# A change to a kernel

A Trainium2 kernel in Tile for eight cores. Each change is traced through the code before it is run; then its result is given, and at the end why.

## The inputs

From the reference program:

~~~python
D_MODEL = 1024
BATCH = 1
SEQ = 2048
DEPTH = 1
GRID_W = 64
CTX_LEN = 256
N_MIXERS = 2
N_A_LAYERS = (DEPTH + N_MIXERS - 1) // N_MIXERS
N_B_LAYERS = DEPTH // N_MIXERS
EPS = 1e-6
HG_EXPAND = 128
HG_HEADS = D_MODEL // HG_EXPAND
HG_DK = HG_EXPAND
HG_DV = D_MODEL // HG_HEADS
HG_F = HG_HEADS * HG_DK
CHUNK = 64
D_RNN = D_MODEL
LRU_BLOCKS = 4
LRU_BW = D_RNN // LRU_BLOCKS
LRU_CONV_W = 4
LRU_C = 8.0
D_FF = 2816
FFN_CONV_W = 3
kernel_name = "hybrid_hgrn2_rglru_convffn_prefix_dit"
_drawn_inputs = setup_float32
def setup_float32(seed: int = 0) -> dict:
    key = jax.random.key(0)
    ks = iter(jax.random.split(key, 32))
    nrm = lambda shape, s: jax.random.normal(next(ks), shape, jnp.float32) * s
    D = D_MODEL
    a0 = jax.random.uniform(next(ks), (N_B_LAYERS, 2, D_RNN), jnp.float32, 0.9, 0.999)
    sig = a0 ** (1.0 / LRU_C)
    lam = jnp.log(sig) - jnp.log1p(-sig)
    return {
        "x": nrm((BATCH, SEQ, D), 1.0),
        "c": nrm((BATCH, D), 1.0),
        "ctx": nrm((BATCH, CTX_LEN, D), 1.0),
        "c_ctx": nrm((D,), 1.0),
        "w_ada": nrm((DEPTH, D, 6 * D), D ** -0.5),
        "b_ada": nrm((DEPTH, 6 * D), 0.02),
        "norm_g": 1.0 + nrm((DEPTH, 2, D), 0.02),
        "hg_w_in": nrm((N_A_LAYERS, D, 5 * D), D ** -0.5),
        "hg_lb_logits": nrm((N_A_LAYERS + 1, 2, HG_F), 0.1),
        "hg_gnorm": 1.0 + nrm((N_A_LAYERS, HG_DV), 0.02),
        "hg_w_out": nrm((N_A_LAYERS, D, D), D ** -0.5),
        "lru_w_in": nrm((N_B_LAYERS, D, 2 * D_RNN), D ** -0.5),
        "lru_conv_w": nrm((N_B_LAYERS, LRU_CONV_W, D_RNN), LRU_CONV_W ** -0.5),
        "lru_conv_b": nrm((N_B_LAYERS, D_RNN), 0.02),
        "lru_wa": nrm((N_B_LAYERS, 2, LRU_BLOCKS, LRU_BW, LRU_BW), LRU_BW ** -0.5),
        "lru_ba": nrm((N_B_LAYERS, 2, D_RNN), 0.02),
        "lru_wx": nrm((N_B_LAYERS, 2, LRU_BLOCKS, LRU_BW, LRU_BW), LRU_BW ** -0.5),
        "lru_bx": nrm((N_B_LAYERS, 2, D_RNN), 0.02),
        "lru_lambda": lam,
        "lru_w_out": nrm((N_B_LAYERS, D_RNN, D), D_RNN ** -0.5),
        "ffn_w_up": nrm((DEPTH, D, 2 * D_FF), D ** -0.5),
        "ffn_conv_w": nrm((DEPTH, FFN_CONV_W, 2 * D_FF), FFN_CONV_W ** -0.5),
        "ffn_conv_b": nrm((DEPTH, 2 * D_FF), 0.02),
        "ffn_w_down": nrm((DEPTH, D_FF, D), D_FF ** -0.5),
        "final_g": 1.0 + nrm((D,), 0.02),
    }
def setup_float32(seed=0):
    import zlib
    import numpy as np
    out = dict(_drawn_inputs(seed))
    spreads = {}
    factors = {'ctx': 8.0,
     'c_ctx': 6.804,
     'norm_g': 3.368,
     'hg_lb_logits': 8.0,
     'hg_gnorm': 4.748,
     'ffn_conv_b': 5.261,
     'final_g': 2.82}
    for name, (base, spread) in spreads.items():
        noise = np.random.default_rng([zlib.crc32(name.encode()), seed]).standard_normal(out[name].shape)
        drawn = base * np.exp(spread * noise) if base else spread * noise
        out[name] = __import__('jax').numpy.asarray(drawn.astype(out[name].dtype))
    for name, factor in factors.items():
        out[name] = (out[name] * factor).astype(out[name].dtype)
    return out
def setup_inputs():
    return {k: jnp.asarray(v).astype(jnp.bfloat16) for k, v in setup_float32(0).items()}
~~~

## The kernel

This version passes the check below. Parts that the changes do not touch are left out, as marked.

~~~python
import numpy as np
from contextlib import ExitStack
from concourse import mybir
import concourse.bass as bass
from concourse.libnrt import PhysicalAddress, get_dma_mask_from_physical
from concourse.replica_groups import logical_to_physical_core_id
from concourse.masks import make_identity
AF = mybir.ActivationFunctionType
ALU = mybir.AluOpType
F32 = mybir.dt.float32
BF = mybir.dt.bfloat16
U16 = mybir.dt.uint16
D = 1024
KT = 8
NB = 4
C = 64
FF = 2816
NF = 22
EPS = 1e-6
GROUPS = [list(range(8))]
O_WOUT = 0
O_Q0 = 16384
O_OSRC = 40960
O_XT = 49280
O_HB = 53440
O_HC = 78016
O_WIN = 90304
O_Q1 = 53440
O_Q2 = 78016
O_ST = 100544
O_Q3 = 100544
O_WDN = 121024
O_TMP = 159424
O_WADA = 188448
O_H2 = 166080
O_AV = 170240
O_LAT = 40960
O_CT = 189760
FG = [(0, 6), (6, 6), (12, 5), (17, 5)]
BO = (0, -1, 1, 2, 3)
LNEXP = "natural_log_exp_and_others"
def input_shard_spec():
    return {}
def kernel(tc, ins, outs):
    nc = tc.nc
    pe, act, dve, pool, sp = nc.tensor, nc.scalar, nc.vector, nc.gpsimd, nc.sync
    out = outs[0]
    es = ExitStack()
    with es:
        def spool(name, bufs=1, **kw):
            return es.enter_context(tc.sbuf_pool(name=name, bufs=bufs, **kw))
# ... lines 52 to 54 left out
        class Reg:
            def __init__(self, base):
                self.o = base
            def tile(self, shape, dt, name):
                n = 1
                for q in shape[1:]:
                    n *= q
                n *= 2 if dt in (BF, U16) else 4
                n = (n + 31) // 32 * 32
                t = mp.tile(shape, dt, name=name, offset=self.o, bufs=1, tag=name)
                self.o += n
                return t
        class Rot:
            def __init__(self, base, specs, bufs=2):
                self.m, self.nb = {}, {}
                for nm, nb, *bf in specs:
                    self.m[nm] = (base, nb)
                    self.nb[nm] = bf[0] if bf else bufs
                    base += nb * self.nb[nm]
                self.end = base
            def tile(self, shape, dt, name, tag=None):
                o, nb = self.m[tag or name]
                return mp.tile(shape, dt, name=name, offset=o, bufs=self.nb[tag or name],
                               tag="rot_" + (tag or name))
        ident = cst.tile([128, 128], BF, name="ident")
        make_identity(nc, ident[:])
        ones = cst.tile([128, 128], BF, name="ones")
        pool.memset(ones[:], 1.0)
        epst = cst.tile([128, 1], F32, name="epst")
        pool.memset(epst[:], EPS)
        half = cst.tile([128, 1], F32, name="half")
        pool.memset(half[:], -0.5)
        DDPOOL = True
# ... lines 88 to 92 left out
        xt = ep.tile([128, 2, D], BF, name="xt")
# ... lines 94 to 97 left out
        vc = cst.tile([16, 128], BF, name="vc")
        act.dma_start(out=vc[0:8, :], in_=ins["c"].rearrange("o (k p) -> (o k) p", p=128))
        act.dma_start(out=vc[8:16, :], in_=ins["c_ctx"].rearrange("(k p) -> k p", p=128))
        wada = epw.tile([128, KT, 256], BF, name="wada")
        wadb = epw.tile([128, KT, 512], BF, name="wadb")
        wada_v = ins["w_ada"][0].rearrange("(k p) n -> p k n", p=128)
        act.dma_start(out=wada[:], in_=wada_v[:, :, bass.ds(apid * 256, 256)])
        ct = ep.tile([32, D], BF, name="ct")
        sp.dma_start(out=ct[:], in_=ins["ctx"][0].rearrange("(r t) d -> r t d", r=8)[bass.ds(pid, 1), :, :]
                     .rearrange("o t d -> (o t) d"))
        win = wr.tile([128, KT, 5, 128], BF, name="win")
        win_v = ins["hg_w_in"][0].rearrange("(k p) (s h n) -> s p k h n", p=128, s=5, h=8)
        def load_win(s):
            return sp.dma_start(out=win[:, :, s, :],
                                in_=win_v[s][:, :, bass.ds(pid, 1), :].rearrange("p k o n -> p k (o n)"))
        load_win(1)
        load_win(2)
        v1 = cst.tile([80, 128], BF, name="v1")
        sp.dma_start(out=v1[0:16, :], in_=ins["norm_g"][0].rearrange("s (k p) -> (s k) p", p=128))
        sp.dma_start(out=v1[16:64, :], in_=ins["b_ada"].rearrange("o (k p) -> (o k) p", p=128))
        sp.dma_start(out=v1[68:69, :], in_=ins["hg_gnorm"][:, :])
        load_win(3)
        lbv = ins["hg_lb_logits"].rearrange("a e (h p) -> h (a e) p", p=128)
        sp.dma_start(out=v1[64:68, :], in_=lbv[bass.ds(pid, 1), :, :].rearrange("o a p -> (o a) p"))
        ps_es = ExitStack()
        pp = ps_es.enter_context(tc.psum_pool(name="pp", bufs=1))
        def after(dmas, inst):
            for d_ in dmas:
                tc.add_manual_dep(d_.ins, inst.ins.name,
                                  mybir.DependencyInfo(mybir.DependencyClass.Sync, mybir.DependencyReason.DATA),
                                  reason="order of the loads")
        act.preload_act_table_set(LNEXP)
        cps = pp.tile([128, 16], BF, name="cps", tag="tp", bufs=1)
        pe.transpose(cps[:], vc[:], ident[0:16, 0:16])
        cf = cst.tile([128, 16], F32, name="cf")
        dve.tensor_copy(out=cf[:], in_=cps[:])
        ce = cst.tile([128, 16], F32, name="ce")
# ... lines 135 to 137 left out
        csil = cst.tile([128, 16], BF, name="csil")
        dve.tensor_tensor(out=csil[:], in0=cf[:], in1=ce[:], op=ALU.mult)
        cs_v = csil[:].rearrange("p (s k) -> p k s", s=2)
        sq = ep.tile([128, D], BF, name="sq")
        sq2 = ep.tile([128, D], BF, name="sq2")
        ss = cst.tile([128, 3], F32, name="ss")
        rs = cst.tile([128, 3], F32, name="rs")
        xs = ep.tile([128, 2, D], BF, name="xs")
        cs = ep.tile([32, D], BF, name="cs")
        hs = ep.tile([128, NB, KT, C], BF, name="hs")
        hcs = ep.tile([128, KT, 32], BF, name="hcs")
        def norm_col(i, n):
            act.activation(out=rs[0:n, i:i + 1], in_=ss[0:n, i:i + 1], func=AF.Ln, scale=1.0 / D, bias=epst[0:n, :])
            act.activation(out=rs[0:n, i:i + 1], in_=rs[0:n, i:i + 1], func=AF.Exp, scale=-0.5)
        for i in range(2):
# ... lines 153 to 159 left out
            t = pp.tile([128, KT, 128], BF, name=f"xps{i}", tag="xp", bufs=1)
# ... lines 161 to 168 left out
        cxps = pp.tile([128, KT, 32], BF, name="cxps", tag="xp", bufs=1)
# ... lines 170 to 172 left out
        vps = pp.tile([128, 80], BF, name="vps", tag="tp", bufs=1)
        pe.transpose(vps[:, 0:69], v1[0:69, :], ident[0:69, 0:69])
        vec = cst.tile([128, 80], F32, name="vec")
        dve.tensor_copy(out=vec[:, 0:69], in_=vps[:, 0:69])
        gainv = vec[:, 68:69]
        msend = cst.tile([128, 6, 2], F32, name="msend")
        mrec1 = cst.tile([128, 8, 2, 2], F32, name="mrec1")
        mrec2 = cst.tile([128, 8, 4, 2], F32, name="mrec2")
        mps = pp.tile([128, 6, 2], F32, name="mps", tag="pj", bufs=4)
# ... lines 182 to 191 left out
        hb = [hp.tile([128, KT, 8, C], BF, name=f"hb{j}") for j in range(3)]
        hc = hp.tile([128, KT, 8, 32], BF, name="hc")
        hb.append(hp.tile([128, KT, 8, C], BF, name="hb3"))
# ... lines 195 to 202 left out
        shb = cst.tile([128, 2, KT], BF, name="shb")
        a1 = cst.tile([128, 2, KT], F32, name="a1")
# ... lines 205 to 209 left out
        after([load_win(s) for s in (0, 4)], a1i)
        after([sp.dma_start(out=wadb[:], in_=wada_v[:, :, bass.ds(pid * 512 + 2048, 512)])], a1i)
        xl = eq.tile([128, 2, D], BF, name="xl")
        sp.dma_start(out=xl[:], in_=ins["x"][0].rearrange("(r i p) d -> r p i d", r=8, p=128)[bass.ds(pid, 1)]
                     .rearrange("o p i d -> p (o i) d"))
        xh = eq.tile([2, D], BF, name="xh")
        sp.dma_start(out=xh[0:1, :], in_=ins["x"][0][bass.ds((pid * 256 + 2047) % 2048, 1), :])
        sp.dma_start(out=xh[1:2, :], in_=ins["x"][0][bass.ds((pid * 256 + 256) % 2048, 1), :])
# ... lines 218 to 221 left out
        hm = cst.tile([128, 2], F32, name="hm")
        after([sp.dma_start(out=hm[:], in_=hmd[bass.ds(pid, 1), :, :].rearrange("o p t -> p (o t)"))], a1i)
        cw = cst.tile([88, 2, 128], BF, name="cw")
        cwv = ins["ffn_conv_w"][0].rearrange("t (m p) -> t m p", p=128)
        after([sp.dma_start(out=cw[0:44, 0, :], in_=cwv[0])], a1i)
        after([sp.dma_start(out=cw[44:88, 0, :], in_=cwv[1])], a1i)
        after([sp.dma_start(out=cw[0:44, 1, :], in_=cwv[2])], a1i)
        after([sp.dma_start(out=cw[44:88, 1, :], in_=ins["ffn_conv_b"][0].rearrange("(m p) -> m p", p=128))], a1i)
        fgb = cst.tile([128, D], BF, name="fgb")
        after([sp.dma_start(out=fgb[:], in_=ins["final_g"][:].partition_broadcast(128))], a1i)
        wout = Reg(O_WOUT).tile([128, KT, D], BF, name="wout")
        wout_v = ins["hg_w_out"][0].rearrange("(k p) n -> p k n", p=128)
        wup_v = ins["ffn_w_up"][0].rearrange("(k p) (s n) -> p s k n", p=128, s=2)
        wupq = [Reg(o).tile([128, 2, KT, n * 128], BF, name=f"wup{i}") for i, (o, (f0, n)) in
                enumerate(zip((O_Q0, O_Q1, O_Q2, O_Q3), FG))]
        wdn = Reg(O_WDN).tile([128, NF, D], BF, name="wdn")
        wdn_v = ins["ffn_w_down"][0].rearrange("(k p) n -> p k n", p=128)
        def load_up(i):
            f0, n = FG[i]
            r = []
            for s_ in range(2):
                for k in range(0, KT, 4):
                    r.append(sp.dma_start(out=wupq[i][:, s_, k:k + 4, :], in_=wup_v[:, s_, k:k + 4, f0 * 128:(f0 + n) * 128]))
            return r
        lm = cst.tile([128, 8], F32, name="lm")
# ... lines 247 to 251 left out
        lb = cst.tile([128, 2], F32, name="lb")
        omlb = cst.tile([128, 2], F32, name="omlb")
        nomlb = cst.tile([128, 2], F32, name="nomlb")
# ... lines 255 to 259 left out
        scm = Reg(O_OSRC + 6144).tile([128, 512], BF, name="scm")
# ... lines 261 to 263 left out
        for d in range(2):
            mt = cst.tile([128, 4, 128], BF, name=f"msk{d}")
# ... lines 266 to 284 left out
        E0 = cst.tile([128, 2, 36], F32, name="E0")
        E1T = cst.tile([128, 2, 36], F32, name="E1T")
        GAM = cst.tile([128, 2, 36], F32, name="GAM")
        vt = [st.tile([128, 2, 128], BF, name="vc_t")] + [st.tile([128, 4, 128], BF, name=f"vt{j}") for j in range(NB)]
        E1 = [[None] * NB for _ in range(2)]
        sbf = st.tile([128, 2, 32, 128], BF, name="sbf")
        sT = [[st.tile([128, 4, 128], BF, name=f"sT{d}{i}") for i in range(2)] for d in range(2)]
        kel = [kelr.tile([128, 512], BF, name=f"kel{d}") for d in range(2)]
# ... lines 293 to 297 left out
        g1 = cst.tile([128, KT], F32, name="g1")
        sh2 = cst.tile([128, KT], F32, name="sh2")
        a2 = cst.tile([128, KT], F32, name="a2")
        g2 = cst.tile([128, KT], F32, name="g2")
        cwt = cst.tile([128, 4, 44], F32, name="cwt")
        xT = Reg(O_XT).tile([128, KT, 258], BF, name="xT")
        g2d = Reg(O_WADA + 4096).tile([128, KT, 128], BF, name="g2d")
        g2b = cst.tile([128, D], BF, name="g2b")
        LT = {}
        def qg_mm():
            bps2 = LT["b"] = pp.tile([128, 8], F32, name="bps2", tag="xp", bufs=1)
            for s, col in ((0, 0), (4, 4)):
                for k in range(KT):
                    pe.matmul(bps2[:, col:col + 1], lhsT=win[:, k, s, :], rhs=shb[:, 0, k:k + 1],
                              start=(k == 0), stop=(k == KT - 1))
        def qg_scale():
            for s, col in ((0, 0), (4, 4)):
                dve.tensor_copy(out=biv[:, col:col + 1], in_=LT["b"][:, col:col + 1])
                for k in range(KT):
                    dve.tensor_scalar(out=win[:, k, s, :], in0=win[:, k, s, :], scalar1=a1[:, 0, k:k + 1], scalar2=None,
                                      op0=ALU.mult)
        def mods_late():
            mps2 = LT["m"] = pp.tile([128, 6, 2], F32, name="mps2", tag="xp", bufs=1)
            for m in range(2, 6):
                for k in range(KT):
                    pe.matmul(mps2[:, m, :], lhsT=wadb[:, k, (m - 2) * 128:(m - 1) * 128], rhs=cs_v[:, k, :],
                              start=(k == 0), stop=(k == KT - 1))
        def mods_send():
            dve.tensor_copy(out=msend[:, 2:6, :], in_=LT["m"][:, 2:6, :])
            with tc.collective(replica_groups=GROUPS, shared_outs=[mrec2[:]], sems=1, stream="m") as cc:
                inc = cc.remote_dma_broadcast_einops(mrec2[:], msend[:, 2:6, :], remote_sem=cc.sems[0],
                                                     repeat="R P M F -> S P R M F")
                cc.wait_inc(cc.sems[0], inc, acquire=[mrec2[:]])
        def g2_vec():
            m2 = mrec2[:].rearrange("p r m s -> p (r m) s")
            dve.tensor_tensor(out=g1[:], in0=m2[:, 0:8, 0], in1=vec[:, 32:40], op=ALU.add)
            dve.tensor_tensor(out=sh2[:], in0=m2[:, 8:16, 0], in1=vec[:, 40:48], op=ALU.add)
            dve.tensor_tensor(out=a2[:], in0=m2[:, 16:24, 0], in1=vec[:, 48:56], op=ALU.add)
            dve.scalar_tensor_tensor(out=a2[:], in0=a2[:], scalar=1.0, in1=vec[:, 8:16], op0=ALU.add, op1=ALU.mult)
            dve.tensor_tensor(out=g2[:], in0=m2[:, 24:32, 0], in1=vec[:, 56:64], op=ALU.add)
            for k in range(KT):
                dve.tensor_scalar(out=g2d[:, k, :], in0=ident[:], scalar1=g2[:, k:k + 1], scalar2=None, op0=ALU.mult)
        def g2_mm(hh):
            t = LT["g", hh] = pp.tile([128, 512], F32, name="g2p", tag="xp", bufs=1)
            pe.matmul(t[:], lhsT=ones[:], rhs=g2d[:, 4 * hh:4 * hh + 4, :], start=True, stop=True)
        def g2_cp(hh):
            dve.tensor_copy(out=g2b[:, hh * 512:hh * 512 + 512], in_=LT["g", hh][:])
        def x_t(i):
            t = LT["x", i] = pp.tile([128, KT, 128], BF, name="xtp", tag="xp", bufs=1)
            for k in range(KT):
                pe.transpose(t[:, k, :], xl[:, i, k * 128:(k + 1) * 128], ident[:])
        def x_tc(i):
            dve.tensor_copy(out=xT[:, :, 1 + 128 * i:129 + 128 * i], in_=LT["x", i][:])
        def x_halo():
            t = LT["h"] = pp.tile([128, KT, 2], BF, name="xtp2", tag="tp", bufs=1)
            for k in range(KT):
                pe.transpose(t[:, k, :], xh[:, k * 128:(k + 1) * 128], ident[0:2, 0:2])
        def x_halo_c():
            dve.tensor_copy(out=xT[:, :, 0:258:257], in_=LT["h"][:])
        def conv_vec(i):
            t = LT["c", i] = pp.tile([128, 88], BF, name="cwp", tag="tp", bufs=1)
            pe.transpose(t[:], cw[:, i, :], ident[0:88, 0:88])
        def conv_vec_c(i):
            dve.tensor_copy(out=cwt[:, 2 * i:2 * i + 2, :].rearrange("p a m -> p (a m)"), in_=LT["c", i][:])
        ms = es.enter_context(ExitStack())
        ms.enter_context(tc.manual_schedule(engines={mybir.EngineType.Activation, mybir.EngineType.PE,
                                                     mybir.EngineType.DVE, mybir.EngineType.Pool}))
        bps = pp.tile([128, 8], F32, name="bps", tag="pj", bufs=4)
        biv = cst.tile([128, 8], F32, name="biv")
        def bias_col(s, which, col):
            for k in range(KT):
                pe.matmul(bps[:, col:col + 1], lhsT=win[:, k, s, :], rhs=shb[:, which, k:k + 1],
                          start=(k == 0), stop=(k == KT - 1))
        wc = Reg(O_OSRC).tile([128, KT, 3, 128], BF, name="wc")
# ... lines 372 to 376 left out
        for k in range(KT):
            act.mul(out=wc[:, k, 0:2, :], in_=win[:, k, 1:3, :], mul=a1[:, 1, k:k + 1])
            dve.tensor_scalar(out=win[:, k, 1:3, :], in0=win[:, k, 1:3, :], scalar1=a1[:, 0, k:k + 1], scalar2=None,
                              op0=ALU.mult)
        vbp = pp.tile([1, 2, 128], F32, name="vbp", tag="tp", bufs=1)
        vbr = cst.tile([1, 2, 128], BF, name="vbr")
# ... lines 383 to 386 left out
        for k in range(KT):
            pool.tensor_scalar(out=wc[:, k, 2, :], in0=win[:, k, 3, :], scalar1=a1[:, 1, k:k + 1], scalar2=0.0,
                               op0=ALU.mult, op1=ALU.add)
            dve.tensor_scalar(out=win[:, k, 3, :], in0=win[:, k, 3, :], scalar1=a1[:, 0, k:k + 1], scalar2=None,
                              op0=ALU.mult)
        after([sp.dma_start(out=wout[:, k:k + 4, :], in_=wout_v[:, k:k + 4, :]) for k in (0, 4)], a1i)
        after(load_up(0), a1i)
        pos = lambda b, d: (0 if d == 0 else 32) if b < 0 else (4 + 8 * b if d == 0 else 8 * b)
        ops = []
        GRP = ((0, -1), (1, 2), (3,))
        NPH = 2 * len(GRP) + 2
        grp_of = {b: i for i, g_ in enumerate(GRP) for b in g_}
        res = {"pj": 4, "tp": 1, "u": 1, "xp": 1, "sg": 6, "kk": 4, "bb": 3, "e2": 2, "kec": 2, "q_": 2, "S0": 5, "S1": 5,
               "ktf": 3}
        class Op:
            def __init__(self, eng, cost, fn, deps=(), acq=None, rel=(), ph=None, ready=0.0, bias=0.0):
                self.eng, self.cost, self.fn, self.deps = eng, cost, fn, [d_ for d_ in deps if d_ is not None]
                self.acq, self.rel, self.ph, self.ready, self.bias = acq, list(rel), ph, ready, bias
                self.readers = 0
                for o in self.rel:
                    o.readers += 1
                self.end = None
                ops.append(self)
        BOL = [(b, d) for b in BO for d in range(2)]
        ARR = {0: 26.0, -1: 27.6, 1: 30.6, 2: 33.6, 3: 36.5}
        T = {}
        M, SGO, KKO, LNO, SCO, DDO, E0O, E2O, EEO, KEO, TPO, KTO = ({} for _ in range(12))
        VO, VCO, UO, GMO = {}, {}, {}, {}
        SB_O = {}
        def w_of(b, d):
            return (lambda k: wc[:, k, d, :]) if b < 0 else (lambda k: win[:, k, 1 + d, :])
        def dims(b):
            n = 256 if b < 0 else 512
            return n, n // C
        def mm512(key, name, w, h, n=512):
            ps = pp.tile([128, 512], F32, name=name, tag="pj", bufs=4)
            for k in range(KT):
                pe.matmul(ps[:, 0:n], lhsT=w(k), rhs=h[:, k, :, :], start=(k == 0), stop=(k == KT - 1))
            T[key] = ps
        def f_m(b, d):
            mm512(("z", b, d), "zps", w_of(b, d), hc if b < 0 else hb[b], dims(b)[0])
        def f_s(b, d):
            n = dims(b)[0]
            sg = T["sg", b, d] = tmp.tile([128, 512], F32, name="sg")
            bc = (5 if b < 0 else 1) + d
            act.activation(out=sg[:, 0:n], in_=T["z", b, d][:, 0:n], func=AF.Sigmoid, bias=biv[:, bc:bc + 1])
        def f_kk(b, d):
            n = dims(b)[0]
            kk = T["kk", b, d] = kkr.tile([128, 512], BF, name="kk")
            pool.tensor_scalar(out=kk[:, 0:n], in0=T["sg", b, d][:, 0:n], scalar1=nomlb[:, d:d + 1],
                               scalar2=omlb[:, d:d + 1], op0=ALU.mult, op1=ALU.add)
        def f_ln(b, d):
            n = dims(b)[0]
            sg = T["sg", b, d]
            act.activation(out=sg[:, 0:n], in_=sg[:, 0:n], func=AF.Ln, scale=omlb[:, d:d + 1], bias=lb[:, d:d + 1])
        def f_scan(b, d):
            n = dims(b)[0]
            lf = T["sg", b, d]
            bb = T["bb", b, d] = tmp.tile([128, 512], F32, name="bb")
            r = slice(None, None, 1 if d == 0 else -1)
            dve.tensor_tensor_scan(out=bb[:, 0:n][:, r], data0=scm[:, 0:n], data1=lf[:, 0:n][:, r], initial=0.0,
                                   op0=ALU.mult, op1=ALU.add)
        def views(b, d):
            n, nch = dims(b)
            ref, last = (C // 2, C - 1) if d == 0 else (C - 1 - C // 2, 0)
            return (T["bb", b, d][:, 0:n].rearrange("p (c t) -> p c t", t=C),
                    T["sg", b, d][:, 0:n].rearrange("p (c t) -> p c t", t=C), ref, last, nch)
        def f_dd(b, d):
            b3, d3, ref, last, nch = views(b, d)
            pool.tensor_tensor(out=d3, in0=b3, in1=b3[:, :, ref:ref + 1].to_broadcast([128, nch, C]), op=ALU.subtract)
        def f_e0(b, d):
            b3, d3, ref, last, nch = views(b, d)
            act.activation(out=E0[:, d, pos(b, d):pos(b, d) + nch], in_=b3[:, :, ref], func=AF.Exp)
        def f_e2(b, d):
            b3, d3, ref, last, nch = views(b, d)
            n = dims(b)[0]
            e2 = T["e2", b, d] = tmp.tile([128, 512], BF, name="e2")
            act.activation(out=e2[:, 0:n], in_=T["sg", b, d][:, 0:n], func=AF.Exp, scale=-1.0)
            act.activation(out=E1T[:, d, pos(b, d):pos(b, d) + nch], in_=d3[:, :, last], func=AF.Exp)
        def f_ee(b, d):
            ee = E1[d][b] = st.tile([128, 512], BF, name=f"qe_{d}_{b}")
            act.activation(out=ee[:], in_=T["sg", b, d][:], func=AF.Exp)
        def f_ke(b, d):
            n = dims(b)[0]
            ke = st.tile([128, 512], BF, name=f"ke_{d}_{b}") if b >= 0 else tmp.tile([128, 256], BF, name="kec")
            dve.tensor_tensor(out=ke[:, 0:n], in0=T["kk", b, d][:, 0:n], in1=T["e2", b, d][:, 0:n], op=ALU.mult)
            T["ke", b, d] = ke
        def f_tp(b, d):
            tp = T["tp", b, d] = pp.tile([128, 4, 128], BF, name="tp", tag="tp", bufs=1)
            for i in range(dims(b)[0] // 128):
                pe.transpose(tp[:, i, :], T["ke", b, d][:, i * 128:(i + 1) * 128], ident[:])
        def f_kt(b, d, eng):
            n4 = dims(b)[0] // 128
            if d == 0:
                kt = mp.tile([128, 4, 128], BF, name=f"kt_{d}_{b}", tag="ktf", bufs=3, offset=ktf)
            else:
                kt = st.tile([128, n4, 128], BF, name=f"kt_{d}_{b}")
            (dve.tensor_copy if eng == "DVE" else act.copy)(out=kt[:, 0:n4, :], in_=T["tp", b, d][:, 0:n4, :])
            T["kt", b, d] = kt
        def f_v(b):
            h = hc if b < 0 else hb[b]
            ps = pp.tile([128, 4, 128], F32, name="vps2", tag="pj", bufs=4)
            g = 4 if b < 0 else 2
            for i in range(dims(b)[0] // 128):
                pe.matmul(ps[:, i, :], lhsT=ones[0:1, :], rhs=vbr[0:1, 1 if b < 0 else 0, :], start=True, stop=False)
                for k in range(KT):
                    w = wc[:, k, 2, :] if b < 0 else win[:, k, 3, :]
                    pe.matmul(ps[:, i, :], lhsT=h[:, k, i * g:(i + 1) * g, :].rearrange("p r t -> p (r t)"), rhs=w,
                              start=False, stop=(k == KT - 1))
            T["v", b] = ps
        def f_vc(b):
            n4 = dims(b)[0] // 128
            act.copy(out=vt[b + 1][:, 0:n4, :], in_=T["v", b][:, 0:n4, :])
        def f_u(b, d):
            ue = pp.tile([128, 4, 128], F32, name="ue", tag="ue")
            uo = pp.tile([128, 4, 128], F32, name="uo", tag="uo")
            kt, v_ = T["kt", b, d], vt[b + 1]
            for i in range(dims(b)[1] // 2):
                pe.matmul(ue[:, i, :], lhsT=kt[0:64, i, :], rhs=v_[0:64, i, :], start=True, stop=True)
                pe.matmul(uo[:, i, :], lhsT=kt[64:128, i, :], rhs=v_[64:128, i, :], start=True, stop=True)
            T["u", b, d] = (ue, uo)
        def f_gam(b, d):
            lo, hi = pos(b, d), pos(b, d) + dims(b)[1]
            step = -1 if d == 0 else 1
            if b < 0:
                lo, hi = (lo + 1, hi) if d == 0 else (lo, hi - 1)
            dve.tensor_tensor(out=GAM[:, d, lo:hi], in0=E0[:, d, lo:hi], in1=E1T[:, d, lo + step:hi + step], op=ALU.mult)
        def f_sbf(b, d, c, eng, prev):
            p = pos(b, d) + c
            step = -1 if d == 0 else 1
            o, i = sbf[:, d, b * 8 + c, :], T["S", prev][:]
            if eng == "Pool":
                pool.tensor_scalar(out=o, in0=i, scalar1=E1T[:, d, p + step:p + step + 1], scalar2=E0[:, d, p:p + 1],
                                   op0=ALU.mult, op1=ALU.mult)
            elif eng == "ACT":
                act.mul(out=o, in_=i, mul=GAM[:, d, p:p + 1])
            else:
                dve.tensor_scalar(out=o, in0=i, scalar1=GAM[:, d, p:p + 1], scalar2=None, op0=ALU.mult)
        def f_st(b, d, c, prev, key):
            u = T["u", b, d][c % 2][:, c // 2, :]
            s2 = T["S", key] = mp.tile([128, 128], F32, name="S", tag=f"S{d}", bufs=5, offset=O_ST + 2560 * d)
            if prev is None:
                dve.tensor_copy(out=s2[:], in_=u)
            else:
                p = pos(b, d) + c
                dve.scalar_tensor_tensor(out=s2[:], in0=T["S", prev][:], scalar=GAM[:, d, p:p + 1], in1=u,
                                         op0=ALU.mult, op1=ALU.add)
        def f_q(b):
            mm512(("q", b), "qps", lambda k: win[:, k, 0, :], hb[b])
        def f_qs(b):
            sg = T["qs", b] = tmp.tile([128, 512], BF, name="sgq", tag="sg")
            act.activation(out=sg[:], in_=T["q", b][:], func=AF.Sigmoid, bias=biv[:, 0:1])
        def f_qq(b):
            q_ = T["q_", b] = tmp.tile([128, 512], BF, name="q_")
            dve.scalar_tensor_tensor(out=q_[:], in0=T["q", b][:], scalar=biv[:, 0:1], in1=T["qs", b][:], op0=ALU.add,
                                     op1=ALU.mult)
        def f_qe(b, d):
            dve.tensor_tensor(out=E1[d][b][:], in0=E1[d][b][:], in1=T["q_", b][:], op=ALU.mult)
        def f_g(b):
            mm512(("g", b), "gps", lambda k: win[:, k, 4, :], hb[b])
        def f_gs(b):
            sg = T["gs", b] = tmp.tile([128, 512], BF, name="sgg", tag="sg")
            act.activation(out=sg[:], in_=T["g", b][:], func=AF.Sigmoid, bias=biv[:, 4:5])
        def f_gg(b):
            g_ = T["gg", b] = st.tile([128, 512], BF, name=f"g_{b}")
            dve.scalar_tensor_tensor(out=g_[:], in0=T["g", b][:], scalar=biv[:, 4:5], in1=T["gs", b][:], op0=ALU.add,
                                     op1=ALU.mult)
        c3 = lambda t_: t_[:].rearrange("p (c t) -> p c t", t=C)
        def f_kel(b, d):
            ea = 0 if d == 0 else 32
            pool.tensor_copy(out=c3(kel[d])[:, :, ea:ea + 32], in_=c3(T["ke", b, d])[:, :, ea:ea + 32])
        def f_sc(b, d):
            sc = T["sc", b, d] = pp.tile([128, 4, 128], F32, name="sc", tag="pj", bufs=4)
            ea, la = (0, 32) if d == 0 else (32, 0)
            ke = T["ke", b, d]
            for i in range(4):
                o3 = sc[:, i, :].rearrange("p (c t) -> p c t", t=C)
                q3 = c3(E1[d][b])[:, 2 * i:2 * i + 2, :]
                pe.matmul(o3[:, :, ea:ea + 32], lhsT=kel[d][:, i * 128:(i + 1) * 128], rhs=q3[:, :, ea:ea + 32],
                          start=True, stop=True)
                pe.matmul(o3[:, :, la:la + 32], lhsT=ke[:, i * 128:(i + 1) * 128], rhs=q3[:, :, la:la + 32],
                          start=True, stop=True)
        def f_mk(b, d, it):
            dve.copy_predicated(out=sT[d][it % 2][:], mask=msk[d][:].bitcast(U16), data=T["sc", b, d][:])
        def f_o(b, it):
            op = T["o", b] = pp.tile([128, 512], F32, name="op", tag="pj", bufs=4)
            for i in range(4):
                sl = op[:, i * 128:(i + 1) * 128]
                pe.matmul(sl, lhsT=vt[b + 1][:, i, :], rhs=sT[0][it % 2][:, i, :], start=True, stop=False)
                pe.matmul(sl, lhsT=vt[b + 1][:, i, :], rhs=sT[1][it % 2][:, i, :], start=False, stop=False)
                for c in (2 * i, 2 * i + 1):
                    for d in range(2):
                        pe.matmul(op[:, c * C:(c + 1) * C], lhsT=sbf[:, d, b * 8 + c, :],
                                  rhs=E1[d][b][:, c * C:(c + 1) * C], start=False, stop=(c % 2 == 1 and d == 1))
        def f_sq(b):
            sq_ = T["osq", b] = tmp.tile([128, 512], BF, name="osq", tag="q_")
            act.activation(out=sq_[:], in_=T["o", b][:], func=AF.Square)
        def f_ms(b):
            m_ = T["ms", b] = pp.tile([128, 512], F32, name="ms", tag="xp", bufs=1)
            pe.matmul(m_[:], lhsT=ones[:], rhs=T["osq", b][:], start=True, stop=True)
        def f_rl(b):
            rr = T["rr", b] = tmp.tile([128, 512], F32, name="orr", tag="bb")
            act.activation(out=rr[:], in_=T["ms", b][:], func=AF.Ln, scale=1.0 / 128, bias=epst[:])
        def f_re(b):
            rb = T["rb", b] = tmp.tile([128, 512], BF, name="orb", tag="e2")
            act.activation(out=rb[:], in_=T["rr", b][:], func=AF.Exp, scale=-0.5)
        def f_gr(b):
            gr = T["gr", b] = kkr.tile([128, 512], BF, name="ogr", tag="kk")
            dve.tensor_tensor(out=gr[:], in0=T["gg", b][:], in1=T["rb", b][:], op=ALU.mult)
        def f_os(b):
            if "osrc" not in T:
                osrc = T["osrc"] = osr.tile([128, 8, 258], BF, name="osrc")
                pool.memset(osrc[:, 0, 0:1], 0.0)
                pool.memset(osrc[:, 7, 257:258], 0.0)
            osrc = T["osrc"]
            dve.scalar_tensor_tensor(out=osrc[:, 2 * b:2 * b + 2, 1:257], in0=T["o", b][:].rearrange("p (s t) -> p s t", s=2),
                                     scalar=gainv, in1=T["gr", b][:].rearrange("p (s t) -> p s t", s=2), op0=ALU.mult,
                                     op1=ALU.mult)
        from functools import partial as P_
        for b, d in BOL:
            hf = 0.5 if b < 0 else 1.0
            gi_ = grp_of[b]
            i = (b, d)
            m = M[i] = Op("PE", 2.0 * hf, P_(f_m, b, d), [M[b_, d_] for b_, d_ in BOL if grp_of[b_] < gi_], acq="pj",
                          ready=ARR[b])
            s = SGO[i] = Op("ACT", .1 + .47 * hf, P_(f_s, b, d), [m], acq="sg", rel=[m], ph=2 * gi_)
            kk = KKO[i] = Op("Pool", .05 + .5 * hf, P_(f_kk, b, d), [s], acq="kk")
            ln = LNO[i] = Op("ACT", .2 + .5 * hf, P_(f_ln, b, d), [s, kk], ph=2 * gi_ + 1)
            sc = SCO[i] = Op("DVE", .05 + 1.08 * hf, P_(f_scan, b, d), [ln], acq="bb")
            dd = DDO[i] = Op("Pool", .05 + 1.1 * hf, P_(f_dd, b, d), [sc], rel=[])
            e0 = E0O[i] = Op("ACT", .1, P_(f_e0, b, d), [sc], rel=[sc], ph=2 * gi_ + 1)
            dd.rel.append(sc)
            sc.readers += 1
            e2 = E2O[i] = Op("ACT", .2 + .44 * hf, P_(f_e2, b, d), [dd], acq="e2", rel=[s], ph=2 * gi_ + 1)
            if b >= 0:
                EEO[i] = Op("ACT", .52, P_(f_ee, b, d), [dd], rel=[s], ph=2 * gi_ + 1)
            ke = KEO[i] = Op("DVE", .08 + .26 * hf, P_(f_ke, b, d), [e2, kk], rel=[kk, e2], acq="kec" if b < 0 else None)
            tp_ = TPO[i] = Op("PE", .27 * hf, P_(f_tp, b, d), [ke], acq="tp", rel=[ke] if b < 0 else [])
            KTO[i] = Op(("ACT", "DVE"), (.5 * hf, .05 + .28 * hf), P_(f_kt, b, d), [tp_], rel=[tp_], acq="ktf" if d == 0 else None)
            if d == 1:
                v = VO[b] = Op("PE", 3.3 * hf, P_(f_v, b), acq="pj", ready=ARR[b])
                VCO[b] = Op("ACT", .48 * hf, P_(f_vc, b), [v], rel=[v])
        qw = Op("PE", .5, qg_mm, [VO[1]], acq="xp")
        qws = [Op("DVE", 2.6, qg_scale, [qw], rel=[qw])]
        def chain(b, d, prev, slot):
            i = (b, d)
            u = UO[i] = Op("PE", .4 if b >= 0 else .2, P_(f_u, b, d), [KTO[i], VCO[b], slot], acq="u",
                           rel=[KTO[i]] if d == 0 else [])
            pb = None if b < 0 else ((b - 1 if b > 0 else -1) if d == 0 else (b + 1 if b < 3 else -1))
            gm = Op("DVE", .08, P_(f_gam, b, d), [E0O[i], E2O[i]] + ([E2O[pb, d]] if pb is not None else []))
            for n_, c in enumerate(range(dims(b)[1]) if d == 0 else range(dims(b)[1] - 1, -1, -1)):
                po = SB_O.get(prev)
                lastc = (b, d, c) in ((NB - 1, 0, 7), (0, 1, 0))
# ... lines 640 to 643 left out
                if b >= 0:
                    SBF_O[b, d].append(Op(("Pool", "ACT", "DVE"), (.42, .3, .2), P_(f_sbf, b, d, c, prev=prev), [gm, po],
                                          rel=[po]))
                prev = key
            return prev
        SBF_O = {(b, d): [] for b in range(NB) for d in range(2)}
        lk = [None, None]
        for b in (-1, 0, 1, 2, 3):
            lk[0] = chain(b, 0, lk[0], None)
        for b in (-1, 3, 2, 1, 0):
            lk[1] = chain(b, 1, lk[1], None)
        QO, QE, GO, GG = {}, {}, {}, {}
        allm = list(M.values())
        for b in (3, 2, 1, 0):
            q = QO[b] = Op("PE", 2.0, P_(f_q, b), allm + qws + list(VCO.values()), acq="pj")
            qs = Op("ACT", .57, P_(f_qs, b), [q], acq="sg", ph=NPH - 2)
            qq = Op("DVE", .66, P_(f_qq, b), [qs], acq="q_", rel=[q, qs])
            for d in range(2):
                QE[b, d] = Op("DVE", .34, P_(f_qe, b, d), [qq, EEO[b, d]], rel=[qq])
        for b in (3, 2, 1, 0):
            g = GO[b] = Op("PE", 2.0, P_(f_g, b), allm + qws + list(VCO.values()), acq="pj")
            gs = Op("ACT", .57, P_(f_gs, b), [g], acq="sg", ph=NPH - 2)
            GG[b] = Op("DVE", .66, P_(f_gg, b), [gs], rel=[g, gs])
        SCR, MK, OO, FIN = {}, {}, {}, {}
        allg = list(GO.values()) + list(QO.values())
        for it, b in enumerate((3, 2, 1, 0)):
            for d in range(2):
                kl = Op("Pool", .34, P_(f_kel, b, d), [KEO[b, d], SCR.get((b + 1, d))])
                sc = SCR[b, d] = Op("PE", .5, P_(f_sc, b, d), [kl, QE[b, d], OO.get(b + 2)], acq="pj")
                MK[b, d] = Op("DVE", .6, P_(f_mk, b, d, it), [sc, OO.get(b + 2)], rel=[sc])
            o = OO[b] = Op("PE", 1.7, P_(f_o, b, it), [MK[b, 0], MK[b, 1], VCO[b]] + SBF_O[b, 0] + SBF_O[b, 1] + allg
                           + list(QE.values()), acq="pj")
            sq_ = Op("ACT", .48, P_(f_sq, b), [o], acq="q_", ph=NPH - 1)
            ms_ = Op("PE", .27, P_(f_ms, b), [sq_], acq="xp", rel=[sq_])
            rl = Op("ACT", .57, P_(f_rl, b), [ms_], acq="bb", rel=[ms_], ph=NPH - 1)
            re = Op("ACT", .52, P_(f_re, b), [rl], acq="e2", rel=[rl], ph=NPH - 1)
            gr = Op("DVE", .34, P_(f_gr, b), [re, GG[b]], acq="kk", rel=[re])
            FIN[b] = Op("DVE", .66, P_(f_os, b), [gr], rel=[gr, o])
        mo = Op("PE", .8, mods_late, acq="xp", bias=100, ready=48.0)
        mod = Op("DVE", .1, mods_send, [mo], rel=[mo], bias=100)
        mod = Op("CC", 7.0, lambda: None, [mod])
        xo = None
        for i in range(2):
            xo = Op("PE", .9, P_(x_t, i), [mo, xo], acq="xp", ready=47.0, bias=-200)
            xo = Op("DVE", .6, P_(x_tc, i), [xo], rel=[xo], bias=-200)
        xo = Op("PE", .3, x_halo, [mo, xo], acq="tp", ready=47.0, bias=-200)
        xo = Op("DVE", .1, x_halo_c, [xo], rel=[xo], bias=-200)
        for i in range(2):
            xo = Op("PE", .1, P_(conv_vec, i), [mo, xo], acq="tp", ready=47.0, bias=-200)
            xo = Op("DVE", .2, P_(conv_vec_c, i), [xo], rel=[xo], bias=-200)
        go = Op("DVE", 1.7, g2_vec, [mod], bias=-300)
        for i in range(2):
            gp = Op("PE", .25, P_(g2_mm, i), [go], acq="xp", bias=-300)
            go = Op("DVE", .6, P_(g2_cp, i), [gp], rel=[gp], bias=-300)
        succ = {o: [] for o in ops}
# ... lines 699 to 705 left out
        def rank(o, memo={}):
            if id(o) not in memo:
                memo[id(o)] = cmin(o) + .12 + max([rank(x) for x in succ[o]], default=0.0)
            return memo[id(o)]
        for o in ops:
            o.pri = rank(o) + o.bias
        now, phase = 25.0, 0
        free = {"PE": 25.0, "ACT": 25.0, "DVE": 25.0, "Pool": 25.0, "CC": 0.0}
        todo = list(ops)
        releases = []
        nph = [sum(1 for o in ops if o.ph == i) for i in range(NPH)]
        LAT = .12
        while todo:
# ... lines 719 to 721 left out
            did = False
            cand = [o for o in todo if o.ready <= now + 1e-9 and all(d_.end is not None and d_.end + LAT <= now + 1e-9
                                                                     for d_ in o.deps)]
            cand.sort(key=lambda o: -o.pri)
            for o in cand:
                engs = o.eng if isinstance(o.eng, tuple) else (o.eng,)
                costs = o.cost if isinstance(o.cost, tuple) else (o.cost,)
                for e_, c_ in zip(engs, costs):
                    if free[e_] > now + 1e-9 or (o.acq and res[o.acq] == 0):
                        continue
                    if o.ph is not None and o.ph != phase:
                        continue
                    if len(engs) > 1:
# ... lines 735 to 746 left out
                    did = True
                    if o.ph is not None:
                        nph[o.ph] -= 1
                        if nph[o.ph] == 0 and phase < NPH - 1:
# ... lines 751 to 755 left out
            if not did:
                nxt = [f for f in free.values() if f > now + 1e-9] + [r[0] for r in releases if r[0] > now + 1e-9]
                nxt += [o.ready for o in todo if o.ready > now + 1e-9]
                nxt += [o.end + LAT for o in ops if o.end is not None and o.end + LAT > now + 1e-9]
                assert nxt, (res, phase, [(o.eng, o.fn.func.__name__, o.fn.args) for o in todo[:30] if hasattr(o.fn, 'func')])
                now = min(nxt)
        wt = pp.tile([128, 512], F32, name="warm0", tag="xp", bufs=1)
# ... lines 763 to 768 left out
        oT = osr.tile([128, 8, 258], BF, name="oT")
# ... lines 770 to 777 left out
        for k in range(0, NF, 4):
            n_ = min(4, NF - k)
            wdl.append(sp.dma_start(out=wdn[:, k:k + n_, :], in_=wdn_v[:, k:k + n_, :]))
        after(wdl, a2a)
        ps_es.close()
        ps_es2 = ExitStack()
        pq = ps_es2.enter_context(tc.psum_pool(name="pq", bufs=1))
        avr = Reg(O_AV)
        ctr = Reg(O_CT)
        latT = avr.tile([128, KT, 258], F32, name="latT")
        sqt = ctr.tile([128, KT, 258], BF, name="sqt")
        r2 = ctr.tile([128, 258], F32, name="r2")
        h2 = Reg(O_H2).tile([128, KT, 258], BF, name="h2")
        identf = cst.tile([128, 128], F32, name="identf")
        dve.tensor_copy(out=identf[:], in_=ident[:])
        lat = Reg(O_LAT).tile([128, 2, D], F32, name="lat")
        av = Reg(O_AV + 8256).tile([128, NF, 256], BF, name="av")
        ft = Rot(O_CT, [("t10", 1024), ("t11", 1024), ("t20", 1024), ("t21", 1024), ("t30", 512), ("t31", 512), ("sl", 512)])
        allr = Reg(O_Q0).tile([128, 2, 2, 8, 512], BF, name="allr")
        UP = {}
        def warm(n_):
            t = pq.tile([128, 512], F32, name="warm", tag="dp", bufs=2)
            for _ in range(n_):
                pe.matmul(t[:], lhsT=ones[:], rhs=wout[:, 0, 0:512], start=True, stop=True)
        def up_new(f, s):
            UP[f, s] = pq.tile([128, 258], F32, name="up", tag="up", bufs=5)
        def up_mm(f, s, k):
            gi = max(i for i in range(4) if FG[i][0] <= f)
            fl = f - FG[gi][0]
            pe.matmul(UP[f, s][:], lhsT=wupq[gi][:, s, k, fl * 128:(fl + 1) * 128], rhs=h2[:, k, :],
                      start=(k == 0), stop=(k == KT - 1))
        def conv(f):
            uu = []
            for s in range(2):
                m = s * NF + f
                up = UP[f, s]
                t1 = ft.tile([128, 256], F32, name="t1", tag=f"t1{s}")
                act.activation(out=t1[:], in_=up[:, 1:257], func=AF.Identity, scale=cwt[:, 1, m:m + 1], bias=cwt[:, 3, m:m + 1])
                t2 = ft.tile([128, 256], F32, name="t2", tag=f"t2{s}")
                dve.scalar_tensor_tensor(out=t2[:], in0=up[:, 0:256], scalar=cwt[:, 0, m:m + 1], in1=t1[:], op0=ALU.mult, op1=ALU.add)
                t3 = ft.tile([128, 256], BF, name="t3", tag=f"t3{s}")
                dve.scalar_tensor_tensor(out=t3[:], in0=up[:, 2:258], scalar=cwt[:, 2, m:m + 1], in1=t2[:], op0=ALU.mult, op1=ALU.add)
                uu.append(t3)
            sl = ft.tile([128, 256], BF, name="sl")
            act.activation(out=sl[:], in_=uu[0][:], func=AF.Silu)
            pool.tensor_tensor(out=av[:, f, :], in0=sl[:], in1=uu[1][:], op=ALU.mult)
        with tc.manual_schedule(engines={mybir.EngineType.PE, mybir.EngineType.Activation, mybir.EngineType.DVE}):
            msp = pq.tile([128, 258], F32, name="msp", tag="mi")
            def ms_mm(m):
                pe.matmul(msp[:], lhsT=ones[:], rhs=sqt[:, m, :], start=(m == 0), stop=(m == KT - 1))
            for m in range(KT):
                yp = pq.tile([128, 258], F32, name="yp", tag="up", bufs=5)
# ... lines 830 to 844 left out
            for m in range(KT):
                hx = mp.tile([128, 258], F32, name="hx", offset=O_CT + 6144, bufs=2)
                dve.scalar_tensor_tensor(out=hx[:], in0=latT[:, m, :], scalar=a2[:, m:m + 1], in1=r2[:],
                                         op0=ALU.mult, op1=ALU.mult)
                act.activation(out=h2[:, m, :], in_=hx[:], func=AF.Identity, bias=sh2[:, m:m + 1])
                pool.tensor_tensor(out=h2[:, m, 0:258:257], in0=h2[:, m, 0:258:257], in1=hm[:], op=ALU.mult)
                for f in range(2):
                    for s in range(2):
                        up_mm(f, s, m)
            conv(0)
            conv(1)
        def lat_tr(i, hh):
            t = pq.tile([128, 4, 128], F32, name="ltp", tag="mi")
            for k in range(4):
                pe.transpose(t[:, k, :], latT[:, hh * 4 + k, 1 + i * 128:129 + i * 128], identf[:])
            act.activation(out=lat[:, i, hh * 512:hh * 512 + 512], in_=t[:].rearrange("p k n -> p (k n)"), func=AF.Copy)
        ms2 = es.enter_context(ExitStack())
        ms2.enter_context(tc.manual_schedule(engines={mybir.EngineType.PE}))
        for f in range(2, NF):
            for s in range(2):
                up_new(f, s)
                for k in range(KT):
                    up_mm(f, s, k)
            conv(f)
            if 7 <= f < 15:
                for i in range(2):
                    pool.memset(allr[:, i, (f - 7) // 4, (f - 7) % 4 * 2:(f - 7) % 4 * 2 + 2, :].bitcast(F32), 0.0)
            if 5 <= f < 9:
                lat_tr((f - 5) // 2, (f - 5) % 2)
        ms2.close()
        l2r = Reg(O_WOUT)
        def to_rank0(i, hh, res):
            dst = allr[:, i, :, :] if hh is None else allr[:, i, hh, :, :]
            with tc.collective(replica_groups=GROUPS, shared_outs=[dst], sems=1, stream=f"o{i}{hh}") as cc:
                for arm in tc.SwitchCoreId([mybir.EngineType.Pool]):
                    r = arm.logical % 8
                    phys = [logical_to_physical_core_id(arm.logical - r + x, arm.node_id_4) for x in range(8)]
                    masks = [get_dma_mask_from_physical(p_, phys[0]) for p_ in phys]
                    home = PhysicalAddress.from_phys(phys[0])
                    cc.remote_dma(dst[:, r, :], res, remote_sem=cc.sems[0], pid=home.pnc, routing_id=home.rid,
                                  dma_engine_mask=masks[r])
                    if r == 0:
                        cc.wait_inc(cc.sems[0], sum(bin(m_).count("1") for m_ in masks), acquire=[dst])
        for i in range(2):
            l2 = l2r.tile([128, D], F32, name=f"l2_{i}")
            junk = l2r.tile([128, D], BF, name=f"junk{i}")
            fs = cst.tile([128, 4], F32, name=f"fs{i}")
            cols = ((0, 512), (512, 1024)) if i == 0 else ((0, 512), (512, 768), (768, 1024))
            for n_, (c0, c1) in enumerate(cols):
                dp = pq.tile([128, 512], F32, name="dp", tag="dp", bufs=2)
# ... lines 895 to 900 left out
            for n_ in range(1, len(cols)):
                pool.tensor_tensor(out=fs[:, 0:1], in0=fs[:, 0:1], in1=fs[:, n_:n_ + 1], op=ALU.add)
            pool.tensor_scalar(out=fs[:, 0:1], in0=fs[:, 0:1], scalar1=1.0 / D, scalar2=EPS, op0=ALU.mult, op1=ALU.add)
            pool.tensor_tensor(out=fs[:, 0:1], in0=fs[:, 0:1], in1=half[:], op=ALU.pow)
            for hh in range(2):
                res = l2r.tile([128, 512], BF, name=f"res{i}{hh}")
                hs_ = slice(hh * 512, hh * 512 + 512)
                dve.scalar_tensor_tensor(out=res[:], in0=l2[:, hs_], scalar=fs[:, 0:1], in1=fgb[:, hs_], op0=ALU.mult, op1=ALU.mult)
                to_rank0(i, hh, res[:])
                sp.dma_start(out=out[0].rearrange("(r i p) d -> i p r d", r=8, p=128)[i][:, :, hs_], in_=allr[:, i, hh])
        ps_es2.close()
~~~

## The check

Each version is built for the chip and then run in the instruction-level simulator with its race detector on. The run must end, and the outputs must be finite and agree with the reference within bounds. A version can fail by a data race, a semaphore race, a deadlock, NaN or inf, wrong values, a read of memory that it has not written, or a refusal by the build. The simulator fills memory that was never written with NaN and refuses most reads of bytes that still belong to an earlier tile. Tile gives a tile its slot at its first write; tiles of one tag take their slots in the order in which the code first writes them, while other ready work may be reordered; a deadlock over slots is found when the kernel is built. The race detector takes semaphore waits and drains, with what follows from them, as order. Queue order serves between TensorE's matmuls and transposes, except in the row-tile case below; on another engine it does not order a compute instruction's write after an earlier compute instruction's read, whatever the distance. It also counts as data races, when nothing orders them, two engines on one PSUM bank and 32-partition quadrant, reads included; two matmuls from different row tiles of one tiling mode into one bank and quadrant; and two Pool instructions in which different Q7 cores both read or both write the same 16 partitions, the cores being counted from each operand's start partition. A wait on an engine's compute instruction covers its earlier compute instructions. Most reads of SBUF or PSUM bytes last written under another tensor's name are refused, padding included.

## Change 1, to the kernel above

~~~diff
--- before.py
+++ after.py
@@ -859,7 +859,7 @@
                 pe.transpose(t[:, k, :], latT[:, hh * 4 + k, 1 + i * 128:129 + i * 128], identf[:])
             act.activation(out=lat[:, i, hh * 512:hh * 512 + 512], in_=t[:].rearrange("p k n -> p (k n)"), func=AF.Copy)
         ms2 = es.enter_context(ExitStack())
-        ms2.enter_context(tc.manual_schedule(engines={mybir.EngineType.PE}))
+        ms2.enter_context(tc.manual_schedule(engines={mybir.EngineType.PE, mybir.EngineType.Pool}))
         for f in range(2, NF):
             for s in range(2):
                 up_new(f, s)
~~~

### Trace

1. The one hunk changes `ms2.enter_context(tc.manual_schedule(...))`: the engine set grows from PE to PE and Pool. No tile, shape, index, tag or bank changes. The Pool instructions traced inside the block are `pool.tensor_tensor(out=av[:, f, :], ...)` in `conv(f)` for f = 2..21, and the two `pool.memset(allr[...])` for f = 7..14. The block ends at `ms2.close()`, so `to_rank0` and the `fs` arithmetic lie outside it.

2. Pool order as now fixed: av(2), ..., av(7), memset(i=0, f=7), memset(i=1, f=7), av(8), memsets for f=8, ..., av(14), memsets for f=14, av(15), ..., av(21). Before the change only PE was held to code order here, so a memset that was not ready could be passed by later `av` products.

3. When can the first memset start? It is the first write of `allr`, so the tile takes its place there. `allr = Reg(O_Q0).tile([128, 2, 2, 8, 512], BF)` has 2·2·8·512 = 16384 elements, 32768 bytes, from 16384 to 49152. `wupq[0]` has 2·8·768 elements, 24576 bytes, from 16384 to 40960. Its last readers are the f = 5 matmuls, since FG[0] is (0, 6). PE runs these before f = 7, so that neighbour closes.

4. The remaining 8192 bytes, 40960 to 49152, need the same test. `O_LAT = 40960`, and `lat = Reg(O_LAT).tile([128, 2, D], F32)` takes 2·1024·4 = 8192 bytes: exactly 40960 to 49152. That is the whole of `allr[:, 1, 1]`. The place belongs to the tile rather than to one slice, so even the memset of `allr[:, 0, 0, 0:2, :]` needs all 32768 bytes.

5. When is `lat` first written and when is it finished? `if 5 <= f < 9: lat_tr(...)` writes it by ScalarE at f = 5, 6, 7 and 8. Its first write precedes the first write of `allr` at f = 7. Could the two coexist without tracking? Then the memsets for f = 11..14 with i = 1 would zero the finished residual, and the version before the change could not agree with the reference. The overlapping tile is therefore waited for: `allr` starts after the last access of `lat`.

6. Where is that last access? The ms2 loop holds no reader of `lat`. The reading lines fall in the left-out part of the final loop, beside `l2` and `dp`. What is printed there fixes the role: `dp` accumulates in PSUM, `l2` is the D-wide float32 row that `res` scales, and `lat` is the transposed residual for it. The down projection contracts over FF = 22·128, so `dp` needs av(0) to av(21). The exact residual instruction is unseen; a residual sum in `l2` must follow `dp`.

7. Is there a way round for the products? `av` is written only in `conv`, by Pool. av(8) now stands behind memset(f=7). The chain is: memset(f=7) waits for the release of `lat`; that waits for its read with `dp`; `dp` waits for av(8)..av(21); these wait behind memset(f=7) on Pool. The cycle closes.

8. Do the other engines stall as well, or could they finish and break it? `sl`, `t30` and `t31` have two buffers each. With av(8) stuck, conv(8) and conv(9) fill both; conv(10) cannot obtain `sl` or `t3`. The `up` tag has five buffers, so PE stops soon after, unable to accumulate f = 21. Even a `lat` reader independent of `av` would have to be hidden in the left-out lines; nothing printed provides it. PE did reach f = 8, so the writes of `lat` themselves are not what blocks.

9. Was the earlier order free of this? With Pool unpinned, av(8)..av(21) go ahead, `dp` and `l2` complete for both i, `lat` is released, and the memsets then run before the transfers that write `allr`. The `fs` operations for i = 1 do not read `allr`, so no cycle is visible there.

10. Other suspicions: the memset operands are SBUF float32 views, with 1024 BF elements as 512 words, legal for Pool. PE order, PSUM tags and collective semaphores are unchanged. Fixed order adds no unordered access, so no race arises from it.

11. Weighing: the only fault is the cycle through the space of `lat` and `allr`, and it holds on every schedule that keeps Pool in code order. It involves slots, so the build should report a deadlock before any simulation.

Verdict before the run: it deadlocks (chance of passing: 6 in 100).

### Result

The version deadlocked.

~~~text
concourse.bass_interp.DeadlockException: Deadlock detected!
Tile dp_3896 (needed by I-3897, InstMatmult from kernel.py::896) is waiting for a slot of tag 'dp' (without tag= or offset=, a tile's tag is its name) of pool 'pq' (bufs=2); all of that tag's slots are held by dp_2672, dp_2698.
Tile allr_1756 (needed by I-2178, InstMemset from kernel.py::871) is waiting for a slot of tag 'allr' (without tag= or offset=, a tile's tag is its name) of pool 'main' (bufs=1); live tiles on the bytes of that tag's free slots: lat_1754.
Tile sl_2292 (needed by I-2293, InstActivation from kernel.py::822) is waiting for a slot of tag 'rot_sl' of pool 'main' (bufs=2); all of that tag's slots are held by sl_2216, sl_2257.
Tile t3_2290 (needed by I-2291, InstTensorScalarPtr from kernel.py::819) is waiting for a slot of tag 'rot_t31' of pool 'main' (bufs=2); all of that tag's slots are held by t3_2214, t3_2255.
Tile t3_2354 (needed by I-2355, InstTensorScalarPtr from kernel.py::819) is waiting for a slot of tag 'rot_t30' of pool 'main' (bufs=2); all of that tag's slots are held by t3_2284, t3_2319.
Tile t2_2358 (needed by I-2359, InstTensorScalarPtr from kernel.py::817) is waiting for a slot of tag 'rot_t21' of pool 'main' (bufs=2); all of that tag's slots are held by t2_2288, t2_2323.
Tile up_2376 (needed by I-2377, InstMatmult from kernel.py::807) is waiting for a slot of tag 'up' (without tag= or offset=, a tile's tag is its name) of pool 'pq' (bufs=5); all of that tag's slots are held by up_2271, up_2306, up_2332, up_2341, up_2367.
If the tiles on a line above must be live at the same time, raise bufs= for their tag or give some of them another tag.
If tiles on the same bytes must be live at the same time, give one of them other bytes, for example with offset= or a larger ring window.
Core 0, ins I-2179, InstMemset from kernel.py::871 deadlocked waiting for instruction I-2178, InstMemset from kernel.py::871 to start in instruction I-2179
[cut]
~~~

## Trying a fix

Step 7 found the cycle: the message has memset I-2178 waiting for `allr_1756` behind live `lat_1754`, while `sl_2292` and `up_2376` wait too. The memsets must leave Pool's fixed order; placing them after `ms2.close()` keeps every product pinned.

~~~diff
--- before.py
+++ after.py
@@ -867,10 +867,10 @@
                     up_mm(f, s, k)
             conv(f)
-            if 7 <= f < 15:
-                for i in range(2):
-                    pool.memset(allr[:, i, (f - 7) // 4, (f - 7) % 4 * 2:(f - 7) % 4 * 2 + 2, :].bitcast(F32), 0.0)
             if 5 <= f < 9:
                 lat_tr((f - 5) // 2, (f - 5) % 2)
         ms2.close()
+        for f in range(7, 15):
+            for i in range(2):
+                pool.memset(allr[:, i, (f - 7) // 4, (f - 7) % 4 * 2:(f - 7) % 4 * 2 + 2, :].bitcast(F32), 0.0)
         l2r = Reg(O_WOUT)
         def to_rank0(i, hh, res):
~~~

All `av` products can now finish without a memset before them, so `dp` completes and `lat` is released. The memsets still precede `to_rank0` in the code and cover the same 32768 bytes. The remaining risk is that the unpinned memsets must let the `fs` work pass while they wait for `lat`; the version before the change needed the same. No tile moves and no space total changes. Chance of passing: 88 in 100.

The patched version passed the check.

The pass confirms that the f = 2..21 products can stay pinned once the memsets leave the block; it was not run on a chip. The patch cures the fault for the check and gives up the memsets' pinned order. "must leave" is too strong: bytes for `allr` clear of `lat` are another place. "every product" excludes av(0) and av(1), traced outside the block. That `lat` is released after `dp` rests on left-out lines. The try's "must let the `fs` work pass" is not shown: no printed line makes the release of `lat` wait for the `fs` work on Pool.

## Why change 1 failed

The deciding rule comes from the message and the code: a tile's first write waits for the live tiles on its bytes, and a pinned queue cannot pass that write. Before the change the same overlap of `lat` and `allr` stood, but Pool was unpinned, so the products could go ahead of the waiting memsets.

On a chip. The build stops while the instructions are being ordered, so no program exists and nothing reaches a chip.

The trace in hindsight. Steps 4 and 7 decided it: the shared bytes 40960 to 49152, then the cycle through Pool order. The message confirms the wait of `allr` on `lat`.

Step 8 is false on one tag: "conv(10) cannot obtain `sl` or `t3`". The `t30` slots are held by t3_2284 and t3_2319. The ids t3_2284, t3_2290 and sl_2292 belong to one trip, the first that stalls, so that trip did get its `t30`; only `t31` and `sl` stalled there.

Step 6 infers the reader of `lat` from left-out lines, and steps 7 and 8 lean on it. The message settles that `lat` was still live, not which instruction reads it. The pass of the patched version fits that reading without showing the line.

To carry over. When an engine is added to `manual_schedule`, check each first write traced on that engine inside the block: if its tile has no other slot to take and its bytes belong to a live tile whose last reader needs work traced later inside the block on the same engine, the build deadlocks.
